# A change to a kernel

A Trainium2 kernel in raw Bass. Each change is traced through the code before it is run; then its result is given, and at the end why.

## The inputs

From the reference program:

~~~python
D_MODEL = 1024
BATCH = 1
SEQ = 256
DEPTH = 1
CHUNK = 64
CONV_DIM = D_MODEL
CONV_WIDTH = 31
GLA_HEADS = 4
GLA_DK = D_MODEL // 2
GLA_DV = D_MODEL
GLA_HK = GLA_DK // GLA_HEADS
GLA_HV = GLA_DV // GLA_HEADS
GATE_RANK = 16
GATE_TAU = 16.0
N_GROUPS = 8
EXPERTS_PER_GROUP = 8
N_EXPERTS = N_GROUPS * EXPERTS_PER_GROUP
TOP_K = 2
D_EXPERT = D_MODEL // 2
MOE_BLOCK = 128
LN_EPS = 1e-5
RMS_EPS = 1e-6
DEEPNORM_ALPHA = (2.0 * DEPTH) ** 0.25
DEEPNORM_BETA = (8.0 * DEPTH) ** -0.25
IN_SPLITS = (CONV_DIM, CONV_DIM, GLA_DK, GLA_DK, GLA_DV, GLA_DV, GATE_RANK, D_MODEL, D_MODEL)
D_IN_PROJ = sum(IN_SPLITS)
PLE_DIM = 256
EPS = 1e-6
LRU_WIDTH = 1024
LRU_BLOCKS = 8
LRU_BLOCK = LRU_WIDTH // LRU_BLOCKS
LRU_CONV = 4
LRU_C = 8.0
N_HEADS = 8
HEAD_DIM = 128
N_KV_HEADS = 2
GROUP = N_HEADS // N_KV_HEADS
ATTN_WIDTH = N_HEADS * HEAD_DIM
KV_WIDTH = N_KV_HEADS * HEAD_DIM
IDX_HEADS = 8
IDX_DIM = 64
TOPK_MAX = 256
Q_BLOCK = 128
N_BUCKETS = 32
MAX_DISTANCE = 128
D_FF = 3072
def setup_inputs(seed=0):
    out = dict(first_inputs(seed))
    for name, value in second_inputs(seed + 1).items():
        if name != "x":
            out[name + "_2"] = value
    return out
def setup_inputs(seed=0):
    import zlib
    import numpy as np
    out = dict(_drawn_inputs(seed))
    spreads = {}
    factors = {'b_in': 3.885,
     'conv_b': 3.681,
     'conv_ln_g': 2.86,
     'conv_ln_b': 5.34,
     'b_conv_out': 4.132,
     'b_gate_up': 3.554,
     'gla_norm_g': 3.708,
     'b_router_group': 6.873,
     'b_router_expert': 7.423,
     'lru_conv_b_2': 4.165,
     'lru_ba_2': 64.0,
     'lru_bx_2': 43.147,
     'q_norm_2': 8.0,
     'k_norm_2': 8.0,
     'ffn_conv_b_2': 8.0,
     'ple_norm_2': 7.568}
    for name, (base, spread) in spreads.items():
        noise = np.random.default_rng([zlib.crc32(name.encode()), seed]).standard_normal(out[name].shape)
        drawn = base * np.exp(spread * noise) if base else spread * noise
        out[name] = __import__('jax').numpy.asarray(drawn.astype(out[name].dtype))
    for name, factor in factors.items():
        out[name] = (out[name] * factor).astype(out[name].dtype)
    return out
~~~

## The kernel

This version passes the check below. Parts that the changes do not touch are left out, as marked.

~~~python
from contextlib import ExitStack
import numpy as np
import concourse.bass as bass
from concourse import mybir
ALU = mybir.AluOpType
ACT = mybir.ActivationFunctionType
F32 = mybir.dt.float32
F32R = mybir.dt.float32r
I32 = mybir.dt.int32
U32 = mybir.dt.uint32
AX_X = mybir.AxisListType.X
P = 128
T = 256
TT = T // P
D = 1024
DC = D // P
UNIT = 4096
RING = 6
V_LAGS = (2, 4)
KEY_LAGS = (6, 11, 16)
GLU_LAG, GATE_LAG = 13, 26
STREAM = 4
ALPHA = 2.0 ** 0.25
CONV_W = 31
CHUNK = 64
NCH = T // CHUNK
H1, HK, HV = 4, 128, 256
RANK = 16
TAU = 16.0
NG, EPG = 8, 8
NE = NG * EPG
SMALL_LOADS = 7
CONSTS = 9
CAP = 32
ROUNDS = T // CAP
PACK = 4
GROUPS = NE // PACK
UPG = 12
ALL_UNITS = GROUPS * UPG
NH, NKV, HD = 8, 2, 128
QPK = NH // NKV
IH, ID = 8, 64
TOPK = 64
NB, MAXD = 32, 128
LRU_W = 4
FF = 3072
FFC = FF // P
FFN_W = 3
PLE = 256
FILL = -1.0e38
TAKEN = -3.0e38
HIDE = -1.0e30
COLS = {}
# ... lines 54 to 61 left out
NCOLS = _n
# ... lines 63 to 95 left out
FEW = 6
def _bank_table():
    table, uses, turn_ = {}, [0] * 8, list(range(FEW))
    for name in TASKS1 + TASKS2:
        b = turn_.pop(0)
        turn_.append(b)
        table[name] = (b, uses[b])
        uses[b] += 1
        if name == "csum":
            turn_ = list(range(FEW, 8)) + turn_
    return table
BANK = _bank_table()
# ... lines 108 to 114 left out
UNITS = (UNITS1, UNITS2)
SPLIT = (UNITS1[1:], [n for n in UNITS2 if n not in ("li3", "pp1_1")])
assert len(UNITS1) % STREAM == 0
def by_rows(name):
    return name[:2] in ("v0", "v1", "dn", "pg", "mo") or name[:3] == "mix"
def build(nc, a, out):
    with ExitStack() as ctx:
        def sb(name, shape, dt=F32):
            return ctx.enter_context(nc.sbuf_tensor(name, shape, dt))
        sems = {}
        def S(name):
            if name not in sems:
                sems[name] = ctx.enter_context(nc.semaphore(name))
            return sems[name]
        banks = [ctx.enter_context(nc.psum_tensor(f"bank{i}", [P, 512], F32)) for i in range(8)]
        shapes = {"ring": [P, RING, UNIT], "slab": [P, 11, 2048], "rows": [P, 3, D]}
        with ExitStack() as names:
            parts = {name: names.enter_context(nc.sbuf_tensor(f"{name}_parts", shape, F32R))
# ... lines 133 to 138 left out
        ident = sb("ident", [P, P])
        alphas = sb("alphas", [P, P])
        ones = sb("ones", [P, P])
        before = sb("before", [P, P])
# ... lines 143 to 155 left out
        bias_dram = nc.dram_tensor("bias_scratch", (NH, 512), F32, kind="Internal").ap()
        def col(name, i=0):
            return cols[:, COLS[name] + i:COLS[name] + i + 1]
        def chan(s):
            return slab[:, s, :].rearrange("p (c t) -> p c t", c=DC)
        def tok(s):
            return slab[:, s, :].rearrange("p (t d) -> p t d", t=TT)
        def half(s, h):
            return slab[:, s, 1024 * h:1024 * h + 1024].rearrange("p (c t) -> p c t", c=4)
# ... lines 165 to 198 left out
        gate_bank, up_bank, low_bank, high_bank = turn_[4:8]
        def states(n, h):
            s, at = ((10, 1024), (4, 0), (4, 1024), (7, 1024))[n]
            return slab[:, s, at + HV * h:at + HV * h + HV]
        kiwi_high = slab[:, 4, 512:512 + DC * 136]
        slotted = slab[:, 5, 896:1024]
        def indexer_head(j, m):
            return 4 * (j // 2) + j % 2 + 2 * m
        def bank(task):
            return banks[BANK[task][0]]
        def take_bank(task):
            b, use = BANK[task]
            if use:
                nc.tensor.wait_ge(S(f"bank_read{b}"), use)
            return bank(task)
        def full(ins, task):
            ins.then_inc(S(f"bank_full{BANK[task][0]}"), 1)
        def wait_full(eng, task):
            b, use = BANK[task]
            eng.wait_ge(S(f"bank_full{b}"), use + 1)
            return bank(task)
        def read(ins, task):
            ins.then_inc(S(f"bank_read{BANK[task][0]}"), 1)
        def wait_read(eng, *tasks):
            for task in tasks:
                b, use = BANK[task]
                eng.wait_ge(S(f"bank_read{b}"), use + 1)
        def home(n):
            return (0, 1, "spare0", "spare1", 2, 3, 4, 5)[n] if n < 8 else (n + 4) % RING
        def unit_place(k, n=None):
            at = home(k + UPG if n is None else n)
            return spare[int(at[-1])] if isinstance(at, str) else ring[:, at, :]
        def wait_expert(eng, k, group, first):
            if first and k < 8:
                at = home(k)
                eng.wait_ge(S(f"{at}_landed" if isinstance(at, str) else f"expert_landed{at}"), 16)
            else:
                eng.wait_ge(S(f"expert_landed{(k + 4) % RING}"), 16 * (2 * group + (k - 8) // RING + 2))
        def wait_used(eng, name):
            if "/" in name:
                eng.wait_ge(S("down_used"), 2 * int(name[2]) + int(name[-1]))
            else:
                wait_full(eng, name)
        def wait_landed(eng, part, name):
            n = UNITS[part].index(name)
            eng.wait_ge(S(f"unit_landed{n % STREAM}"), 16 * (part * (len(UNITS1) // STREAM) + n // STREAM + 1))
        def split_count(part, name):
            return 2 * (part * len(SPLIT[0]) + SPLIT[part].index(name)) + part
        KIWI_COUNT = 2 * len(SPLIT[0])
        def halves(part, name):
            slot_, high = ring[:, UNITS[part].index(name) % STREAM, :], ring[:, STREAM + SPLIT[part].index(name) % 2, :]
            if by_rows(name):
                return [tuple(x[:, 2048 * h:2048 * h + 2048] for x in (slot_, high)) for h in range(2)]
            return [tuple(x.rearrange("p (c n) -> p c n", c=DC)[:, :, 256 * h:256 * h + 256] for x in (slot_, high))
                    for h in range(2)]
        def r32(ap):
            return bass.AP(parts[ap.tensor.name], ap.offset, ap.ap)
# ... lines 256 to 266 left out
        def _(sp):
            sp.dma_start(slab[:, 0, :], a["xT"]).then_inc(S("xt_landed"), 16)
            for n, name in enumerate(UNITS1):
                if n >= STREAM:
                    wait_used(sp, UNITS1[n - STREAM])
                if name == "yc3":
                    wait_full(sp, "csq")
                    sp.dma_start(tok(2), a["x"].rearrange("o (t p) d -> p (o t) d", p=P)).then_inc(S("x_landed"), 16)
                    wait_read(sp, "v0_1", "v1_1")
                    sp.dma_start(rows[:, 0, :], a["ln1_b"].partition_broadcast(P)).then_inc(S("ln1b_landed"), 16)
# ... lines 277 to 286 left out
            def expert_unit(group, k, place, landed):
                name, quarter = ("w1", "w3", "w2")[k // 4], k % 4
                four = bass.ds(PACK * group, PACK) if not isinstance(group, int) else slice(PACK * group, PACK * group + PACK)
                rows_ = 2 if k < 8 else 1
                src = a[name][four].rearrange("e (p c) n -> p e c n", p=P)[:, :, rows_ * quarter:rows_ * quarter + rows_, :]
                sp.dma_start(place.rearrange("p (e c n) -> p e c n", e=PACK, c=rows_), src).then_inc(S(landed), 16)
            def early(n):
                at = home(n)
                expert_unit(0, n, unit_place(n, n), f"{at}_landed" if isinstance(at, str) else f"expert_landed{at}")
            def stream_group(group, number, first=0):
                for k in range(first, UPG):
                    sp.wait_ge(S("unit_used"), UPG * number + k - 5)
                    at = (k + 4) % RING
                    expert_unit(group, k, ring[:, at, :], f"expert_landed{at}")
# ... lines 301 to 346 left out
        def _(pool):
            g = nc.gpsimd
            g.memset(ident[:], 0.0).then_inc(S("consts_begun"), 1)
            g.memset(alphas[:], 0.0).then_inc(S("consts_begun"), 1)
            g.memset(before[:], 1.0).then_inc(S("consts_begun"), 1)
# ... lines 352 to 377 left out
            def weights_low(part, *names):
                for name in names:
                    for h, (w, high) in enumerate(halves(part, name)):
                        pool.wait_ge(S("high_ready"), split_count(part, name) + h + 1)
                        g.tensor_tensor(r32(w), w, r32(high), ALU.subtract).then_inc(S("low_ready"), 1)
            weights_low(0, *SPLIT[0])
            pool.wait_ge(S("x1_ready"), TT)
            pool.dma_start(rows[:, 1, :], a["ln2_g"].partition_broadcast(P)).then_inc(S("ln2_landed"), 16)
            pool.dma_start(rows[:, 2, :], a["ln2_b"].partition_broadcast(P)).then_inc(S("ln2_landed"), 16)
# ... lines 387 to 410 left out
        def _(pe):
            mm = nc.tensor.matmul
            units = [0, 0]
            def unit(part=0, cols_=512):
                name = UNITS[part][units[part]]
                s = units[part] % STREAM
                units[part] += 1
                w = ring[:, s, :].rearrange("p (c n) -> p c n", n=cols_)
                if name not in SPLIT[part]:
                    wait_landed(pe, part, name)
                    return w
                high = ring[:, STREAM + SPLIT[part].index(name) % 2, :].rearrange("p (c n) -> p c n", n=cols_)
                return high, w, split_count(part, name)
            def products(out_, w, x, swap, wcol, xcol, half_, start=True, stop=True,
                         arrive=None):
                def one(wp, xp, first, last):
                    l, r = (xp, wp) if swap else (wp, xp)
                    return mm(out_, l, r, start=start and first, stop=stop and last)
# ... lines 429 to 448 left out
                return ins
            def chan_major(w, x, tasks, arrive=None):
                for i, task in enumerate(tasks):
                    o = take_bank(task)
                    for m in range(2):
                        f = P * (2 * i + m)
                        last = products(o[:, T * m:T * m + T], w, x, False, slice(f, f + P), slice(0, T), i,
                                        arrive=None if i + m else arrive)
                    full(last, task)
            def token_major(w, x, tasks):
                for t, task in enumerate(tasks):
                    o = take_bank(task)
                    full(products(o[:], w, x, True, slice(0, 512), slice(P * t, P * t + P), None), task)
            def tile_by_tile(ws, x, pre, arrive=None):
                for t in range(TT):
                    for u, w in enumerate(ws):
                        o = take_bank(f"{pre}{u}_{t}")
                        last = products(o[:], w, x, True, slice(0, 512), slice(P * t, P * t + P), None,
                                        arrive=None if t + u else arrive)
                        full(last, f"{pre}{u}_{t}")
            def as_counted(name):
                return {2 * j: lambda j=j: pe.wait_ge(S(name), j + 1) for j in range(4)}
            def as_turned(x):
                return {4 * k: lambda k=k: wait_read(pe, f"{x}t{k}", f"{x}t{2 + k}") for k in range(2)}
            def turn(src, tasks, ready, done=0, tiles=(0, 1)):
                for t in tiles:
                    pe.wait_ge(S(ready), done + t + 1)
                    for k in range(2):
                        o = take_bank(tasks[2 * t + k])
                        for i in range(4):
                            c = 4 * k + i
                            last = nc.tensor.transpose(o[:, P * i:P * i + P], src[:, t, P * c:P * c + P], ident[:])
                        full(last, tasks[2 * t + k])
            xT = chan(0)
            pe.wait_ge(S("xt_landed"), 16)
            pe.wait_ge(S("first_half_landed"), 16)
            w = ring[:, 0, :].rearrange("p (c n) -> p c n", c=DC)
            chan_major(w, xT, ["g0"])
            w = unit()[:, :, 256:512]
            chan_major(w, xT, ["g1"])
            xTs = xt_parts
            pe.wait_ge(S("xt_high"), 1)
            pe.wait_ge(S("xt_low"), 1)
            chan_major(unit(), xTs, ["a0", "a1"])
            chan_major(unit(), xTs, ["g2", "g3"])
            chan_major(unit(), xTs, ["a2", "a3"])
            chan_major(unit(), xTs, ["k0", "k1"])
            pe.wait_ge(S("small_landed"), 16 * SMALL_LOADS)
            o = take_bank("fl")
            for c in range(DC):
                last = mm(o[0:RANK, 0:T], w_flr[:, c, :], xT[:, c, :], start=c == 0, stop=c == DC - 1)
            full(last, "fl")
            pe.wait_ge(S("small_landed"), 16 * SMALL_LOADS)
# ... lines 502 to 537 left out
            for h in range(H1):
                o = take_bank(f"o{h}")
                for m in range(2):
                    for n in range(NCH):
                        st = states(n, h)[:, P * m:P * m + P]
                        last = mm(o[:, T * m + CHUNK * n:T * m + CHUNK * n + CHUNK], st,
                                  half(7, 0)[:, h, CHUNK * n:CHUNK * n + CHUNK], start=True, stop=True)
                full(last, f"o{h}")
            chan_major(unit(), xTs, ["gb0", "gb1"])
            for j in range(2):
                pe.wait_ge(S("osq_ready"), 2 * j + 2)
                o = take_bank(f"osum{j}")
                for m in range(2):
                    h = 2 * j + m
                    for k in range(2):
                        last = mm(o[:, T * m:T * m + T], ones[:], chan(5)[:, 2 * h + k, :], start=k == 0, stop=k == 1)
                full(last, f"osum{j}")
            pe.wait_ge(S("consts_ready"), CONSTS)
            o = take_bank("csum")
            for c in range(DC):
                if c % 4 == 0:
                    pe.wait_ge(S("conv_tap"), (4 * CONV_W + 2) * (c // 4 + 1))
                last = mm(o[:, 0:T], ones[:], chan(3)[:, c, :], start=c == 0, stop=c == DC - 1)
            full(last, "csum")
            chan_major(unit(), xTs, ["gb2", "gb3"])
            o = take_bank("csq")
            pe.wait_ge(S("csq_ready"), 1)
            for c in range(DC):
                last = mm(o[:, 0:T], ones[:], chan(2)[:, c, :], start=c == 0, stop=c == DC - 1)
            full(last, "csq")
            pe.wait_ge(S("gla_low"), 1)
            chan_major(unit(), gla_parts, ["yg0", "yg1"])
            chan_major(unit(), gla_parts, ["yg2", "yg3"])
            pe.wait_ge(S("conv_low"), 1)
            chan_major(unit(), conv_parts, ["yc0", "yc1"])
            chan_major(unit(), conv_parts, ["yc2", "yc3"])
            tile_by_tile([unit(), unit()], merged_parts, "mix", arrive=as_counted("merged_low"))
            pe.wait_ge(S("small_landed"), 16 * SMALL_LOADS)
            for t in range(TT):
                turn(tok(0), [f"x1t{j}" for j in range(4)], "x1_ready", tiles=(t,))
                wait_read(pe, f"x1t{2 * t}", f"x1t{2 * t + 1}")
                if t == 0:
                    o = take_bank("lg")
                for c in range(DC):
                    last = mm(o[:, 128 * t:128 * t + 72], chan(1)[:, c, P * t:P * t + P], w_route[:, c, :],
                              start=c == 0, stop=c == DC - 1)
            full(last, "lg")
            wait_read(pe, *TASKS1[-8:-4])
            pe.wait_ge(S("consts_ready"), CONSTS)
            for t in range(TT):
                for hf in range(2):
                    mm(acc[t][hf][:], alphas[:], tok(0)[:, t, 512 * hf:512 * hf + 512], start=True, stop=False)
            pe.wait_ge(S("mask_ready"), 1)
            pe.wait_ge(S("consts_ready"), CONSTS)
            o = take_bank("pos")
            mm(o[:, 0:64], before[:], mask[:, 0, :], start=True, stop=True)
            mm(o[:, 64:128], before[:], mask[:, 1, :], start=True, stop=False)
            mm(o[:, 64:128], ones[:], mask[:, 0, :], start=False, stop=True)
            mm(o[:, 128:192], ones[:], mask[:, 0, :], start=True, stop=False)
            full(mm(o[:, 128:192], ones[:], mask[:, 1, :], start=False, stop=True), "pos")
            wait_read(pe, "pos", "lg")
            pe.wait_ge(S("x1_ready"), TT)
            def gather(number):
                pe.wait_ge(S("sel_ready"), number + 1)
                for c in range(DC):
                    b = (low_bank, high_bank)[c // 4]
                    for t in range(TT):
                        last = mm(b[:, P * (c % 4):P * (c % 4) + P], tok(0)[:, t, c::DC],
                                  sel[:, t, :, :].rearrange("p j s -> p (j s)"), start=t == 0, stop=t == 1)
                last.then_inc(S("xg_full"), 1)
            def gate_up(number, group_, w, first):
                b = (gate_bank, up_bank)[w]
                for quarter in range(4):
                    k = 4 * w + quarter
                    wait_expert(pe, k, number, first)
                    wt = unit_place(k, k if first else None).rearrange("p (e c n) -> p e c n", e=PACK, c=2)
                    for i in range(2):
                        c = 2 * quarter + i
                        for j in range(PACK):
                            last = mm(b[CAP * j:CAP * j + CAP, :], xg[:, c, CAP * j:CAP * j + CAP], wt[:, j, i, :],
                                      start=c == 0, stop=c == DC - 1, tile_position=(0, CAP * j))
                    last.then_inc(S("unit_used"), 1)
            def turn_hidden(number):
                pe.wait_ge(S("hid_ready"), number + 1)
                for m in range(4):
                    last = nc.tensor.transpose(gate_bank[:, P * m:P * m + P], hid[:, m::4], ident[:])
                last.then_inc(S("hid_t_full"), 1)
            def turn_spread(number):
                pe.wait_ge(S("selw_ready"), number + 1)
                for t in range(TT):
                    last = nc.tensor.transpose(up_bank[:, P * t:P * t + P],
                                               selw[:, t, :, :].rearrange("p j s -> p (j s)"), ident[:])
                last.then_inc(S("spread_full"), 1)
            def down(number, first):
                pe.wait_ge(S("hid_t_copied"), number + 1)
                for m in range(4):
                    wait_expert(pe, 8 + m, number, first)
                    wt = unit_place(8 + m, 8 + m if first else None).rearrange("p (e n) -> p e n", e=PACK)
                    for hf, b in enumerate((low_bank, high_bank)):
                        for j in range(PACK):
                            last = mm(b[CAP * j:CAP * j + CAP, :], hid_t[:, m, CAP * j:CAP * j + CAP],
                                      wt[:, j, 512 * hf:512 * hf + 512], start=m == 0, stop=m == 3,
                                      tile_position=(0, CAP * j))
                    last.then_inc(S("unit_used"), 1)
            def combine(number, ends=False, again=False):
                pe.wait_ge(S("spread_copied"), number + 1)
                pe.wait_ge(S("y0_copied"), number + 1)
                pe.wait_ge(S("y1_copied"), number + 1)
                for t in range(TT):
                    for hf in range(2):
                        last = mm(acc[t][hf][:], spread[:, P * t:P * t + P], y_sb[:, 512 * hf:512 * hf + 512],
                                  start=False, stop=ends, skip_group_check=again)
                last.then_inc(S("combined"), 1)
            def wait_xg(number):
                pe.wait_ge(S("xg0_copied"), number + 1)
                pe.wait_ge(S("xg1_copied"), number + 1)
            def group(number, first=False, final=False):
                wait_xg(number)
                gate_up(number, number, 0, first)
                if not first:
                    pe.wait_ge(S("spread_copied"), number)
                gate_up(number, number, 1, first)
                if not first:
                    combine(number - 1)
                if not final:
                    gather(number + 1)
                turn_hidden(number)
                turn_spread(number)
                if not final:
                    wait_xg(number + 1)
                down(number, first)
            pe.wait_ge(S("consts_ready"), CONSTS)
            gather(0)
            group(0, first=True)
            with pe.Fori(1, GROUPS - 1) as it:
                group(it)
            group(GROUPS - 1, final=True)
            combine(GROUPS - 1, ends=True)
            more = pe.value_load(over[0:1, 0:1], min_val=0, max_val=1)
            with pe.If(more > 0):
                with pe.Fori(1, ROUNDS) as r:
                    with pe.Fori(0, GROUPS) as it:
                        n = r * GROUPS + it
                        pe.wait_ge(S("y0_copied"), n)
                        pe.wait_ge(S("y1_copied"), n)
                        gather(n)
                        wait_xg(n)
                        gate_up(n, it, 0, False)
                        gate_up(n, it, 1, False)
                        turn_hidden(n)
                        turn_spread(n)
                        down(n, False)
                        combine(n, again=True)
            turn(tok(1), [f"x2t{j}" for j in range(4)], "xn_ready")
            xn = xn_parts
            pe.wait_ge(S("small2_landed"), 48)
            kiwi_parts = (kiwi_high.rearrange("p (c n) -> p c n", c=DC),
                          slab[:, 6, 0:DC * 136].rearrange("p (c n) -> p c n", c=DC), KIWI_COUNT)
            o = take_bank("kiwi_k")
            full(products(o[:, 0:T], kiwi_parts, xn, False, slice(0, P), slice(0, T), 0,
                          arrive=as_turned("x2")), "kiwi_k")
            o = take_bank("kiwi_w")
            for t in range(TT):
                last = products(o[:, 8 * t:8 * t + 8], kiwi_parts, xn, True, slice(P, P + 8), slice(P * t, P * t + P), 0)
            full(last, "kiwi_w")
            o = take_bank("relb")
            full(mm(o[0:NH, 0:511], slab[0:NB, 9, 0:NH], slab[0:NB, 9, 16:16 + 511], start=True, stop=True), "relb")
            chan_major(unit(1), xn, ["lx0", "lx1"])
            chan_major(unit(1), xn, ["lx2", "lx3"])
            chan_major(unit(1), xn, ["lg_0", "lg_1"])
            chan_major(unit(1), xn, ["lg_2", "lg_3"])
            w = unit(1)
            chan_major(w, xn, ["kk"])
            o = take_bank("vv")
            for t in range(TT):
                last = products(o[:, T * t:T * t + T], w, xn, True, slice(256, 512), slice(P * t, P * t + P), 1)
            full(last, "vv")
            chan_major(unit(1), xn, ["qi0", "qi1"])
            wait_read(pe, "kiwi_k", "qi0", "qi1")
            for t in range(TT):
                n = P * (t + 1)
                for j in range(4):
                    o = take_bank(f"dots{t}_{j}")
                    for m in range(2):
                        h = indexer_head(j, m)
# ... lines 723 to 751 left out
            for t in range(TT):
                n = P * (t + 1)
                for j in range(4):
                    o = take_bank(f"log{t}_{j}")
                    for m in range(2):
                        h = 2 * j + m
                        last = mm(o[:, T * m:T * m + n], chan(9)[:, h, P * t:P * t + P], kT[:, h // QPK, 0:n],
                                  start=True, stop=True)
                    full(last, f"log{t}_{j}")
            chan_major(unit(1), lru_parts, ["ya2", "ya3"])
            for t in range(TT):
                pe.wait_ge(S("probs_ready"), t + 1)
                for s in range(t + 1):
                    for k in range(2):
                        o = take_bank(f"pt{t}_{s}_{k}")
                        for m in range(4):
                            last = nc.tensor.transpose(o[:, P * m:P * m + P], lgt[:, 4 * k + m, P * s:P * s + P],
                                                       ident[:])
                        full(last, f"pt{t}_{s}_{k}")
                wait_read(pe, *[f"pt{t}_{s}_{k}" for s in range(t + 1) for k in range(2)])
                for k in range(2):
                    o = take_bank(f"pv{t}_{k}")
                    for s in range(t + 1):
                        last = mm(o[:, 0:512], v2[:, s, HD * k:HD * k + HD],
                                  prob_t[:, s, 4 * k:4 * k + 4, :].rearrange("p h t -> p (h t)"),
                                  start=s == 0, stop=s == t)
                    full(last, f"pv{t}_{k}")
                chan_major(unit(1), xn, [f"gd{2 * t}", f"gd{2 * t + 1}"])
            pe.wait_ge(S("att_low"), 2)
            chan_major(unit(1), att_parts, ["yb0", "yb1"])
            chan_major(unit(1), att_parts, ["yb2", "yb3"])
            tile_by_tile([unit(1), unit(1)], merged2_parts, "mo", arrive=as_counted("merged2_low"))
            turn(tok(4), [f"x3t{j}" for j in range(4)], "xn_ready", TT)
            for i in range(6):
                chan_major(unit(1), xn, [f"fg{i}_0", f"fg{i}_1"], arrive=None if i else as_turned("x3"))
                chan_major(unit(1), xn, [f"fu{i}_0", f"fu{i}_1"])
            for u in range(2):
                o = [take_bank(f"dn{u}_{t}") for t in range(TT)]
                for k in range(3):
                    if u == 0:
                        pe.wait_ge(S("hid_low"), 2 * k + 2)
                    w = unit(1)
                    x = [part[:, DC * k:DC * k + DC, :] for part in hid_parts]
                    for t in range(TT):
                        last = products(o[t][:], w, x, True, slice(0, 512), slice(P * t, P * t + P), None,
                                        start=k == 0, stop=k == 2)
                        if k == 2:
                            full(last, f"dn{u}_{t}")
                    if k < 2:
                        last.then_inc(S("down_used"), 1)
            pe.wait_ge(S("p_landed"), 16)
            w = unit(1, 1024)
            pT = rows[:, 2, 0:512].rearrange("p (c t) -> p c t", c=2)
            for u in range(2):
                for t in range(TT):
                    o = take_bank(f"pp{u}_{t}")
                    for c in range(2):
                        last = mm(o[:], pT[:, c, P * t:P * t + P], w[:, c, 512 * u:512 * u + 512],
                                  start=c == 0, stop=c == 1)
                    full(last, f"pp{u}_{t}")
            turn(tok(4), [f"x4t{j}" for j in range(4)], "xn_ready", 2 * TT)
            tile_by_tile([unit(1), unit(1)], xn, "pg", arrive=as_turned("x4"))
        @block.scalar
        def _(act):
            A = nc.scalar.activation
            def per_chunk(tasks, dst, func, bias=None, scale=1.0, first=0):
                for i, task in enumerate(tasks):
                    o = wait_full(act, task)
                    for m in range(2):
                        c = first + 2 * i + m
                        b = col(bias, c) if bias else 0.0
                        ins = A(dst[:, c, :], o[:, T * m:T * m + T], func, bias=b, scale=scale)
                    read(ins, task)
            def weights_high(part, *names):
                for name in names:
                    k = SPLIT[part].index(name)
                    wait_landed(act, part, name)
                    if k >= 2:
                        wait_used(act, SPLIT[part][k - 2])
                    for w, high in halves(part, name):
                        A(r32(high), w, ACT.Copy).then_inc(S("high_ready"), 1)
            act.wait_ge(S("xt_landed"), 16)
# ... lines 834 to 913 left out
            for j in range(4):
                t, k = divmod(j, 2)
                o = wait_full(act, f"x1t{j}")
                read(A(chan(1)[:, 4 * k:4 * k + 4, P * t:P * t + P], o[:].rearrange("p (c n) -> p c n", c=4), ACT.Copy),
                     f"x1t{j}")
# ... lines 919 to 924 left out
            def take_xg(number):
                act.wait_ge(S("xg_full"), number + 1)
                A(slab[:, 1, 0:512], low_bank[:], ACT.Copy).then_inc(S("xg0_copied"), 1)
            def silu_gate(number):
                act.wait_ge(S("unit_used"), UPG * number + 4)
                A(silu_sb, gate_bank[:], ACT.Silu).then_inc(S("silu_ready"), 1)
            def take_hidden(number):
                act.wait_ge(S("hid_t_full"), number + 1)
                A(slab[:, 1, 1536:2048], gate_bank[:], ACT.Copy).then_inc(S("hid_t_copied"), 1)
            def take_y(number):
                act.wait_ge(S("unit_used"), UPG * number + UPG)
                A(y_sb[:, 0:512], low_bank[:], ACT.Copy).then_inc(S("y0_copied"), 1)
            wait_read(act, "lg")
            wait_read(act, "pos")
            take_xg(0)
# ... lines 940 to 961 left out
            for t in range(TT):
                act.wait_ge(S("ln_stats"), TT + t + 1)
                A(small[:, 46 + t:47 + t], small[:, 43 + 2 * t:44 + 2 * t], ACT.Sqrt, bias=eps_ln[:]
                  ).then_inc(S("ln_std"), 1)
            def rms_tile(t, dst, done, at):
                A(tok(dst)[:, t, :], tok(10)[:, t, :], ACT.Square, accum_out=small[:, at + t:at + t + 1]
                  ).then_inc(S("rms_sum"), 1)
                act.wait_ge(S("rms_sum"), done + t + 1)
                A(small[:, at + 2 + t:at + 3 + t], small[:, at + t:at + t + 1], ACT.Sqrt, bias=eps_rms[:],
                  scale=1.0 / D).then_inc(S("rms_root"), 1)
                act.wait_ge(S("rms_inverse"), done + t + 1)
                A(tok(dst)[:, t, :], tok(10)[:, t, :], ACT.Copy, scale=small[:, at + 2 + t:at + 3 + t]
                  ).then_inc(S("xn_ready"), 1)
            for t in range(TT):
                act.wait_ge(S("x2_ready"), t + 1)
                rms_tile(t, 1, 0, 50)
            def take_turned(tasks, gain):
                for i, task in enumerate(tasks):
                    o = wait_full(act, task)
                    t, k = divmod(i, 2)
                    for m in range(4):
                        ins = A(r32(chan(0)[:, 4 * k + m, P * t:P * t + P]), o[:, P * m:P * m + P], ACT.Copy,
                                scale=col(gain, 4 * k + m))
                    ins.then_inc(S("xn_high"), 1)
# ... lines 986 to 988 left out
            weights_high(1, "lx3")
            o = wait_full(act, "kiwi_k")
            read(A(kiT, o[:, 0:T], ACT.Copy), "kiwi_k")
            o = wait_full(act, "kiwi_w")
            read(A(slab[:, 8, 1792:1808], o[:, 0:16], ACT.Copy, scale=IH ** -0.5), "kiwi_w")
            o = wait_full(act, "relb")
# ... lines 995 to 997 left out
            def load_bias(t):
                src = bass.AP(bias_dram.tensor, bias_dram.offset + P * t, [[1, P], [512, NH], [1, T]])
                act.dma_start(slab[:, 2, :].rearrange("p (h j) -> p h j", h=NH), src
                              ).then_inc(S("bias_landed"), 16)
# ... lines 1002 to 1138 left out
        def _(dve):
            v = nc.vector
            stt, ts, tt = v.scalar_tensor_tensor, v.tensor_scalar, v.tensor_tensor
            def glu_input(js):
                for j in js:
                    wait_read(dve, f"g{j}")
                    o = wait_full(dve, f"a{j}")
                    for m in range(2):
                        c = 2 * j + m
                        ins = stt(chan(2)[:, c, :], o[:, T * m:T * m + T], col("b_conv_a", c), chan(1)[:, c, :],
                                  ALU.add, ALU.mult)
                    read(ins, f"a{j}")
                wait_read(dve, *[f"a{j}" for j in js])
            def long_conv(half_, base, between):
# ... lines 1153 to 1156 left out
                for lag in range(CONV_W):
                    j = CONV_W - 1 - lag
                    for c, sum_ in zip(chunks, sums):
# ... lines 1160 to 1162 left out
                        else:
                            dve.wait_ge(S(done), base + n - 3)
                            out_ = dst[:, c, lag:T] if lag == CONV_W - 1 else sum_[:, lag:T]
                            ins = stt(out_, src[:, c, 0:T - lag], wc, sum_[:, lag:T], ALU.mult, ALU.add)
                        ins.then_inc(S(done), 1)
                        n += 1
                    if lag in between:
                        between[lag]()
                for i in range(2):
                    c = 4 * half_ + 2 * i
                    v.tensor_copy(dst[:, c:c + 2, 0:CONV_W - 1],
                                  banks[FEW + i][:].rearrange("p (m t) -> p m t", m=2)[:, :, 0:CONV_W - 1]
                                  ).then_inc(S(done), 1)
                    n += 1
                dve.wait_ge(S(done), base + n)
                return base + n
            def causal_conv(src, dst, w, width, bias, chunks, done, base, between=None):
                n = 0
                for j in reversed(range(width)):
                    lag = width - 1 - j
                    for i, (cs, cd, cw) in enumerate(chunks):
# ... lines 1184 to 1186 left out
                        else:
                            dve.wait_ge(S(done), base + n - len(chunks) + 1)
                            ins = stt(dst[:, cd, lag:T], src[:, cs, 0:T - lag], wc, dst[:, cd, lag:T],
                                      ALU.mult, ALU.add)
                        n += 1
                        ins.then_inc(S(done), 1)
                    if between and lag in between:
                        between[lag]()
                dve.wait_ge(S(done), base + n)
                return base + n
            def low_part(full_, high, low):
                return tt(r32(low), full_, r32(high), ALU.subtract)
            dve.wait_ge(S("xt_high"), 1)
            low_part(slab[:, 0, :], slab[:, 8, :], slab[:, 9, :]).then_inc(S("xt_low"), 1)
            def take_v(u):
                dve.wait_ge(S("small_landed"), 16 * SMALL_LOADS)
                for t in range(TT):
                    o = wait_full(dve, f"v{u}_{t}")
                    read(tt(tok(6)[:, t, 512 * u:512 * u + 512], o[:], rows[:, 0, 512 * u:512 * u + 512], ALU.add),
                         f"v{u}_{t}")
# ... lines 1207 to 1209 left out
            def gate_negabs():
                wait_read(dve, "z0", "z1")
                stt(la, z, -1.0, z, ALU.mult, ALU.min).then_inc(S("negabs_ready"), 1)
# ... lines 1213 to 1224 left out
            def decay_keys():
                dve.wait_ge(S("decay_ready"), 1)
                wait_read(dve, "k0", "k1")
                tt(half(5, 0), half(4, 0), la, ALU.mult).then_inc(S("kdec_ready"), 1)
            def turned_keys():
                for t in range(TT):
                    o = wait_full(dve, f"kdt{t}")
                    read(v.tensor_copy(slab[:, 5, 1024 + 512 * t:1536 + 512 * t], o[:]), f"kdt{t}")
# ... lines 1233 to 1305 left out
            dve.wait_ge(S("x_scaled"), TT)
            def layer_norm(src, dst, t, g, b, at, std_at, done):
                k = done + t
                st = small[:, 160 + 12 * t:172 + 12 * t].rearrange("p (a b) -> p a b", a=2)
                for u in range(2):
                    v.bn_stats(st[:, u, :], src[u]).then_inc(S("ln_bn"), 1)
                dve.wait_ge(S("ln_bn"), 2 * k + 2)
                v.bn_aggr(small[:, at + 2 * t:at + 2 * t + 2], st).then_inc(S("ln_stats"), 1)
# ... lines 1314 to 1326 left out
            for t in range(TT):
# ... lines 1328 to 1331 left out
                wait_read(dve, f"mix0_{t}", f"mix1_{t}")
                layer_norm([x[:, t, 0:512], x[:, t, 512:1024]], tok(0), t, rows[:, 2, :], rows[:, 0, :], 16, 20, 0).then_inc(S("x1_ready"), 1)
            dve.wait_ge(S("x1_ready"), TT)
            dve.wait_ge(S("small_landed"), 16 * SMALL_LOADS)
            o = wait_full(dve, "lg")
            for t in range(TT):
                ins = tt(logit[:, t, :], o[:, 128 * t:128 * t + 72], b_route[:], ALU.add)
            read(ins, "lg")
            wait_read(dve, "lg")
            dve.wait_ge(S("consts_ready"), CONSTS)
            for t in range(TT):
# ... lines 1343 to 1411 left out
            def choose(f, number):
                m = meta_store[:, bass.ds(f, 1), :] if not isinstance(f, int) else meta_store[:, f:f + 1, :]
                v.tensor_copy(slab[:, 3, 512:528], m.rearrange("p a b -> p (a b)")).then_inc(S("metaf_ready"), 1)
                dve.wait_ge(S("metaf_ready"), number + 1)
                tt(sel, slots[:].rearrange("p (a j s) -> p a j s", a=1, j=PACK).broadcast_to([P, TT, PACK, CAP]),
                   meta_f[:, 0:2, :].rearrange("p t (j a) -> p t j a", a=1).broadcast_to([P, TT, PACK, CAP]),
                   ALU.is_equal).then_inc(S("sel_ready"), 1)
            def weigh(number):
                dve.wait_ge(S("sel_ready"), number + 1)
                tt(selw, sel, meta_f[:, 2:4, :].rearrange("p t (j a) -> p t j a", a=1).broadcast_to([P, TT, PACK, CAP]),
                   ALU.mult).then_inc(S("selw_ready"), 1)
            def take_xg(number):
                dve.wait_ge(S("xg_full"), number + 1)
                v.tensor_copy(slab[:, 1, 512:1024], high_bank[:]).then_inc(S("xg1_copied"), 1)
            def hidden(number):
                dve.wait_ge(S("silu_ready"), number + 1)
                dve.wait_ge(S("unit_used"), UPG * number + 8)
                tt(hid, silu_sb, up_bank[:], ALU.mult).then_inc(S("hid_ready"), 1)
            def take_spread(number):
                dve.wait_ge(S("spread_full"), number + 1)
                v.tensor_copy(spread, up_bank[:, 0:256]).then_inc(S("spread_copied"), 1)
            def take_y(number):
                dve.wait_ge(S("unit_used"), UPG * number + UPG)
                v.tensor_copy(y_sb[:, 512:1024], high_bank[:]).then_inc(S("y1_copied"), 1)
# ... lines 1436 to 1470 left out
            for t in range(TT):
                layer_norm([acc[t][hf][:] for hf in range(2)], tok(10), t, rows[:, 1, :], rows[:, 2, :], 42, 46, TT
                           ).then_inc(S("x2_ready"), 1)
            def rms_inverses(done, at):
                for t in range(TT):
                    dve.wait_ge(S("rms_root"), done + t + 1)
                    rs = small[:, at + 2 + t:at + 3 + t]
                    v.reciprocal(rs, rs).then_inc(S("rms_inverse"), 1)
            def low_turned(tasks, gain, done):
                for i, task in enumerate(tasks):
                    o = wait_full(dve, task)
                    dve.wait_ge(S("xn_high"), done + i + 1)
                    t, k = divmod(i, 2)
                    for m in range(4):
                        c = 4 * k + m
                        ins = stt(r32(xn_parts[1][:, c, P * t:P * t + P]), o[:, P * m:P * m + P], col(gain, c),
                                  r32(xn_parts[0][:, c, P * t:P * t + P]), ALU.mult, ALU.subtract)
                    read(ins, task)
# ... lines 1489 to 1517 left out
            for j in range(4):
                wait_read(dve, f"lx{j}")
                causal_conv(chan(1), chan(2), "lru_w", LRU_W, "lru_b", [(2 * j + m,) * 3 for m in range(2)],
                            "lru_tap", 2 * LRU_W * j)
            wait_read(dve, "kiwi_w")
            steps = 0
            for t in range(TT):
# ... lines 1525 to 1589 left out
            def take_lru(js):
                for j in js:
                    wait_read(dve, f"gc{j}")
                    o = wait_full(dve, f"ya{j}")
                    m3 = slab[:, 3, 512 * j:512 * j + 512]
                    read(tt(m3, o[:], m3, ALU.mult), f"ya{j}")
# ... lines 1596 to 1640 left out
            def residual(pre, by_tile):
                for i in range(2):
                    for j in range(2):
                        u, t = (j, i) if by_tile else (i, j)
                        o = wait_full(dve, f"{pre}{u}_{t}")
                        xs = tok(10)[:, t, 512 * u:512 * u + 512]
                        read(tt(xs, xs, o[:], ALU.add), f"{pre}{u}_{t}")
# ... lines 1648 to 1650 left out
            def hidden_low(i):
                dve.wait_ge(S("hid_high"), i + 1)
                tt(r32(hid_parts[1][:, 4 * i:4 * i + 4, :]), half(5, i % 2), r32(hT[:, 4 * i:4 * i + 4, :]),
                   ALU.subtract).then_inc(S("hid_low"), 1)
# ... lines 1655 to 1677 left out
            for t in range(TT):
                for u in range(2):
                    wait_read(dve, f"pg{u}_{t}", f"pp{u}_{t}")
                    gate = tok(4)[:, t, 512 * u:512 * u + 512]
                    tt(gate, gate, tok(5)[:, t, 512 * u:512 * u + 512], ALU.mult).then_inc(S("ple_step"), 1)
                    dve.wait_ge(S("ple_step"), 2 * t + u + 1)
                    xs = tok(10)[:, t, 512 * u:512 * u + 512]
                    tt(xs, xs, gate, ALU.add).then_inc(S("out_ready"), 1)
def _bucket_rows():
    dist = np.maximum(np.arange(511) - (T - 1), 0)
    exact = NB // 2
    far = exact + (np.log(np.maximum(dist, 1).astype(np.float32) / exact) / np.float32(np.log(MAXD / exact))
                   * (NB - exact)).astype(np.int32)
    bucket = np.where(dist < exact, dist, np.minimum(far, NB - 1))
    return (np.arange(NB)[:, None] == bucket[None, :]).astype(np.float32)
def _unit(w):
    return w.reshape(-1, P, w.shape[1]).transpose(1, 0, 2).reshape(P, -1)
# ... lines 1695 to 1700 left out
    def two(w):
        return [w[:, 0:512], w[:, 512:1024]]
# ... lines 1703 to 1707 left out
    lx, lg, q2, k2, v2, qi, ki, wi, gc, gd = (w2[:, at[j]:at[j + 1]] for j in range(10))
# ... lines 1709 to 1725 left out
    def per_channel(x):
        return x.reshape(-1, P).T
    cols = np.zeros((P, NCOLS), np.float32)
    def put(name, x):
        cols[:x.shape[0], COLS[name]:COLS[name] + x.shape[1]] = x
# ... lines 1731 to 1755 left out
def kernel(**inputs):
    import concourse.bacc as bacc
    from concourse.bass_utils import run_bass_kernel_spmd
    nc = bacc.Bacc("TRN2", target_bir_lowering=False, num_devices=1)
    arrays, aps = {}, {}
    for name, x in _layout(inputs).items():
        x = np.ascontiguousarray(x)
        arrays[f"in_{name}"] = x
        aps[name] = nc.dram_tensor(f"in_{name}", x.shape, mybir.dt.from_np(x.dtype), kind="ExternalInput").ap()
    out = nc.dram_tensor("out", (1, T, D), F32, kind="ExternalOutput").ap()
    build(nc, aps, out)
    return run_bass_kernel_spmd(nc, [arrays], core_ids=[0]).results[0]["out"]
~~~

## The check

Each version is built for the chip and then run in the instruction-level simulator with its race detector on. The run must end, and the outputs must be finite and agree with the reference within bounds. A version can fail by a data race, a semaphore race, a deadlock, NaN or inf, wrong values, a read of memory that it has not written, or a refusal by the build. The simulator fills memory that was never written with NaN and refuses most reads of bytes that still belong to an earlier tile. The race detector takes semaphore waits and drains, with what follows from them, as order. Queue order serves between TensorE's matmuls and transposes, except in the row-tile case below; on another engine it does not order a compute instruction's write after an earlier compute instruction's read, whatever the distance. It also counts as data races, when nothing orders them, two engines on one PSUM bank and 32-partition quadrant, reads included; two matmuls from different row tiles of one tiling mode into one bank and quadrant; and two Pool instructions in which different Q7 cores both read or both write the same 16 partitions, the cores being counted from each operand's start partition. A wait on an engine's compute instruction covers its earlier compute instructions. Most reads of SBUF or PSUM bytes last written under another tensor's name are refused, padding included.

## Change 1, to the kernel above

~~~diff
--- before.py
+++ after.py
@@ -470,8 +470,14 @@
                 return {2 * j: lambda j=j: pe.wait_ge(S(name), j + 1) for j in range(4)}
             def as_turned(x):
                 return {4 * k: lambda k=k: wait_read(pe, f"{x}t{k}", f"{x}t{2 + k}") for k in range(2)}
-            def turn(src, tasks, ready, done=0, tiles=(0, 1)):
+            def keep_busy(task, n):
+                o = take_bank(task)
+                for _ in range(n):
+                    mm(o[:, 384:512], ident[:], ident[:], start=True, stop=True)
+            def turn(src, tasks, ready, done=0, tiles=(0, 1), fill=(0, 0)):
                 for t in tiles:
+                    if fill[t]:
+                        keep_busy(tasks[2 * t], fill[t])
                     pe.wait_ge(S(ready), done + t + 1)
                     for k in range(2):
                         o = take_bank(tasks[2 * t + k])
@@ -565,6 +571,7 @@
             for c in range(DC):
                 last = mm(o[:, 0:T], ones[:], chan(2)[:, c, :], start=c == 0, stop=c == DC - 1)
             full(last, "csq")
+            keep_busy("yg0", 24)
             pe.wait_ge(S("gla_low"), 1)
             chan_major(unit(), gla_parts, ["yg0", "yg1"])
             chan_major(unit(), gla_parts, ["yg2", "yg3"])
@@ -574,7 +581,9 @@
             tile_by_tile([unit(), unit()], merged_parts, "mix", arrive=as_counted("merged_low"))
             pe.wait_ge(S("small_landed"), 16 * SMALL_LOADS)
             for t in range(TT):
-                turn(tok(0), [f"x1t{j}" for j in range(4)], "x1_ready", tiles=(t,))
+                turn(tok(0), [f"x1t{j}" for j in range(4)], "x1_ready", tiles=(t,), fill=(0, 4))
+                if t == 0:
+                    keep_busy("lg", 10)
                 wait_read(pe, f"x1t{2 * t}", f"x1t{2 * t + 1}")
                 if t == 0:
                     o = take_bank("lg")
@@ -667,6 +676,8 @@
                     wait_xg(number + 1)
                 down(number, first)
             pe.wait_ge(S("consts_ready"), CONSTS)
+            for _ in range(6):
+                mm(low_bank[:, 384:512], ident[:], ident[:], start=True, stop=True)
             gather(0)
             group(0, first=True)
             with pe.Fori(1, GROUPS - 1) as it:
@@ -688,8 +699,9 @@
                         turn_spread(n)
                         down(n, False)
                         combine(n, again=True)
-            turn(tok(1), [f"x2t{j}" for j in range(4)], "xn_ready")
+            turn(tok(1), [f"x2t{j}" for j in range(4)], "xn_ready", fill=(44, 3))
             xn = xn_parts
+            keep_busy("kiwi_k", 9)
             pe.wait_ge(S("small2_landed"), 48)
             kiwi_parts = (kiwi_high.rearrange("p (c n) -> p c n", c=DC),
                           slab[:, 6, 0:DC * 136].rearrange("p (c n) -> p c n", c=DC), KIWI_COUNT)
@@ -781,7 +793,8 @@
             chan_major(unit(1), att_parts, ["yb0", "yb1"])
             chan_major(unit(1), att_parts, ["yb2", "yb3"])
             tile_by_tile([unit(1), unit(1)], merged2_parts, "mo", arrive=as_counted("merged2_low"))
-            turn(tok(4), [f"x3t{j}" for j in range(4)], "xn_ready", TT)
+            turn(tok(4), [f"x3t{j}" for j in range(4)], "xn_ready", TT, fill=(8, 6))
+            keep_busy("fg0_0", 9)
             for i in range(6):
                 chan_major(unit(1), xn, [f"fg{i}_0", f"fg{i}_1"], arrive=None if i else as_turned("x3"))
                 chan_major(unit(1), xn, [f"fu{i}_0", f"fu{i}_1"])
@@ -809,7 +822,8 @@
                         last = mm(o[:], pT[:, c, P * t:P * t + P], w[:, c, 512 * u:512 * u + 512],
                                   start=c == 0, stop=c == 1)
                     full(last, f"pp{u}_{t}")
-            turn(tok(4), [f"x4t{j}" for j in range(4)], "xn_ready", 2 * TT)
+            turn(tok(4), [f"x4t{j}" for j in range(4)], "xn_ready", 2 * TT, fill=(6, 6))
+            keep_busy("pg0_0", 9)
             tile_by_tile([unit(1), unit(1)], xn, "pg", arrive=as_turned("x4"))
         @block.scalar
         def _(act):
~~~

### Trace

1. The diff, hunk by hunk.
 - Hunk 1: `keep_busy(task, n)` calls `take_bank(task)` and writes `n` matmuls of `ident` by `ident` to columns 384:512 of that bank, with no increment. `turn` gains `fill`, and the fill runs before `pe.wait_ge(S(ready), done + t + 1)`.
 - Hunk 2: 24 fillers in the bank of `yg0`.
 - Hunk 3: 4 fillers in the bank of `x1t2`, 10 in the bank of `lg`.
 - Hunk 4: 6 fillers in `low_bank` before `gather(0)`.
 - Hunk 5: 44 fillers in the bank of `x2t0`, 3 in that of `x2t2`, 9 in that of `kiwi_k`.
 - Hunk 6: 8 and 6 in `x3t0` and `x3t2`, 9 in `fg0_0`.
 - Hunk 7: 6 and 6 in `x4t0` and `x4t2`, 9 in `pg0_0`.

2. Legality. `ident[:]` is fp32 [128,128] in SBUF and the output is [128,128] fp32, 512 bytes inside one 2 KiB bank. K, M and N are 128. Each filler has `start=True, stop=True`. This closes as legal.

3. Is `ident` complete at the first filler? Before `csum` the PE executes `pe.wait_ge(S("consts_ready"), CONSTS)`, ahead of `keep_busy("yg0", 24)`. The PE keeps that observation for all later fillers. Closed.

4. Does calling `take_bank` twice upset a count? It only waits on `bank_read{b} >= use`; increments come from `full` and `read`, which the fillers do not call. The second call meets the same threshold. No semaphore value changes.

5. Do the fillers damage accumulation bits? By the Trainium skill's PSUM page, a start matmul clears the bits of the whole bank on the quadrants it writes, and the data elsewhere stays. The ordinary tasks begin their own groups with start after the fillers. `lg` has none of its groups open when its 10 fillers run at t=0, and its results are in columns 0:72 and 128:200. Closed for those.

6. `yg0`. After `csum` the rotation becomes banks 6 and 7 followed by the six others. Banks 6 and 7 hold the convolution sums, and `csum` waits for the `conv_tap` counts including the final copies. The filler waits for the last reader of its bank by `take_bank`, as `chan_major` would. Between the filler and the first real `yg0` matmul there is only the wait `gla_low`. No new cycle: the moved wait crosses no PE product.

7. `x1t2` and `lg`. The fillers move `take_bank` ahead of `x1_ready >= 2`, respectively ahead of the reads of `x1t0` and `x1t1`. Previous occupants of both banks are earlier tasks released by `read`, so the bank counter covers them. The eight-way rotation keeps `x1t2` off the bank of `lg`. Closed, no deadlock either, since only waits were crossed.

8. Hunk 4. `low_bank` is in `turn_[4:8]`. Before it stand `wait_read(pe, "pos", "lg")` and the earlier waits on the `x1t` reads. `acc` has open groups (start without stop), but the live banks of the MoE stage must be distinct from `low_bank`. `gather` then starts its own groups. Closed.

9. Hunk 5 is different, because `acc` is used outside the `bank_read` bookkeeping. Which banks are `acc`? The assignment is in omitted lines, so printed uses must tell.
 - Before the first write to `acc` stands `wait_read(pe, *TASKS1[-8:-4])`. Before the gather banks are reused stands `wait_read(pe, "pos", "lg")`.
 - `acc` is written before `pos` is taken and must survive `pos`; `lg` may still be being read by DVE. So `acc` excludes both, and the explicit wait fits the banks of `TASKS1[-8:-4]`.
 - The other four are `turn_[4:8]`: `gate_bank, up_bank, low_bank, high_bank`, the banks of the last four tasks.

10. Which bank has `x2t0`? `_bank_table` pops the front and appends it. From `csum` on, all eight banks rotate, and far more than eight tasks follow. The last eight TASKS1 tasks thus hold eight distinct banks, and the first task of TASKS2 takes the bank of `TASKS1[-8]`. The PE's first TASKS2 use is `x2t0`. `_tasks` is partly left out, but with that order `x2t0..x2t3` take the four `acc` banks, and `kiwi_k` takes the first MoE bank.

11. Who last used that bank? `combine(GROUPS - 1, ends=True)` is the final matmul into `acc[t][hf]`, 512 columns each, incrementing `combined`. DVE then runs `layer_norm([acc[t][hf][:] for hf in range(2)], tok(10), t, ...)`, whose `v.bn_stats(st[:, u, :], src[u])` reads all 512 columns. No `read(...)` is attached, so `bank_read{b}` does not cover it.

12. What ordered the old transposes after that read? `pe.wait_ge(S("xn_ready"), 1)` follows the chain: DVE `x2_ready`, ScalarE `act.wait_ge(S("x2_ready"), t + 1)`, then `rms_tile`'s `xn_ready`. `take_bank("x2t0")` waits only for a reader from TASKS1, met before the MoE stage.

13. The new order on the PE: `combine`, `value_load(over)`, the `If` with `more` at 0 or 1, then `keep_busy("x2t0", 44)`, and only afterwards `xn_ready >= 1`. Does any of these wait for `layer_norm`? `combine` waits `spread_copied`, `y0_copied`, `y1_copied`, all earlier than the last sum. `value_load` reads `over`, which the visible code relates to overflow, not to the norm. Nothing orders filler write against the DVE read.

14. Result in columns 384:512 of the first `acc` bank: the PE writes the identity product while DVE starts on the same bank, all four quadrants. The PSUM page says a TensorE write and a VectorE read of one bank and quadrant at once collide. If the filler lands first, tokens 0..127 also lose 128 channels of x2. `keep_busy("x2t2", 3)` repeats this before `xn_ready >= 2`: `xn_ready >= 1` shows only tile 0's normalisation done.

15. The rest. `kiwi_k` comes after both `xn_ready` waits, and its bank's MoE readers were awaited through `hid_t_copied`. `x3t`, `fg0_0`, `x4t` and `pg0_0` use banks whose occupants release through `read`; their `take_bank` suffices.

16. Weighing. Every filler but those of the `x2t` tasks is covered by the bank counter or a named wait. The `x2t0` fillers overwrite an accumulator bank with no wait on its DVE reader. This is met on every schedule as an unordered pair; wrong values would be the companion effect. The remaining doubt is the unseen assignment of `acc` and the order of TASKS2. The forecast is a data race on the PSUM bank.

Verdict before the run: it fails with a data race (chance of passing: 9 in 100).

### Result

The version failed with a data race.

~~~text
PsumBankConflict: PSUM bank conflict (core 0): DVE READ(bank1) and the earlier PE WRITE(bank1) both use PSUM bank 1, partitions 0-31, and nothing orders them: the earlier instruction is PE instruction #3800 and engine DVE is only synchronized with PE instructions through #3793.
Prior Instruction I-3460 :  PE Matmult out=[dt.float32@bank1_set+384:[[512, 128], [1, 128]]] in=[dt.float32@ident_set:[[128, 128], [1, 128]], dt.float32@ident_set:[[128, 128], [1, 128]]] start_tensor_calc=True stop_tensor_calc=True tile_size=(128, 128) tile_position=(0, 0) 
Current Instruction I-9199 : DVE BNStats wait:S[ln2_landed]>=32 out=[dt.float32@small_set+160:[[192, 128], [1, 6]]] in=[dt.float32@bank1_set:[[512, 128], [1, 512]]]  update:S[ln_bn]++1
~~~

## Trying a fix

Step 14 found this: prior instruction I-3460, PE #3800, is an `x2t0` filler in bank1 columns 384:512; I-9199 is `layer_norm`'s `v.bn_stats` reading all 512. DVE knows PE only through #3793. Both `x2t` fills need an idle bank; `low_bank` is released by `y0_copied`.

~~~diff
--- before.py
+++ after.py
@@ -471,12 +471,12 @@
             def as_turned(x):
                 return {4 * k: lambda k=k: wait_read(pe, f"{x}t{k}", f"{x}t{2 + k}") for k in range(2)}
-            def keep_busy(task, n):
-                o = take_bank(task)
+            def keep_busy(task, n, idle=None):
+                o = take_bank(task) if idle is None else idle
                 for _ in range(n):
                     mm(o[:, 384:512], ident[:], ident[:], start=True, stop=True)
-            def turn(src, tasks, ready, done=0, tiles=(0, 1), fill=(0, 0)):
+            def turn(src, tasks, ready, done=0, tiles=(0, 1), fill=(0, 0), idle=None):
                 for t in tiles:
                     if fill[t]:
-                        keep_busy(tasks[2 * t], fill[t])
+                        keep_busy(tasks[2 * t], fill[t], idle)
                     pe.wait_ge(S(ready), done + t + 1)
                     for k in range(2):
@@ -700,5 +700,5 @@
                         down(n, False)
                         combine(n, again=True)
-            turn(tok(1), [f"x2t{j}" for j in range(4)], "xn_ready", fill=(44, 3))
+            turn(tok(1), [f"x2t{j}" for j in range(4)], "xn_ready", fill=(44, 3), idle=low_bank)
             xn = xn_parts
             keep_busy("kiwi_k", 9)
~~~

The 44 and 3 fillers still precede their `xn_ready` waits, but write `low_bank`, whose last reader is ScalarE's `take_y`; the final `combine`, in either branch, has waited for `y0_copied`. The transposes keep their old order after `bn_stats`, and no count changes. The next task there starts a fresh group. The risk is an unseen reader of `low_bank`, or another filler whose fault the first message hid; both seem small. Chance of passing: 89 in 100.

The patched version passed the check.

The run confirms that the detector finds no conflict once both fills use `low_bank`; it does not test either fill alone, and the patched version was not run on a chip. The patch cures the fault, adds no wait and keeps all fillers. "Both `x2t` fills need an idle bank" is false: only the `x2t0` fill did. That the next task in `low_bank` starts a fresh group rests partly on left-out lines.

## Why change 1 failed

The deciding rule is that two engines may not use one PSUM bank and quadrant without order, reads included. It stands in the check's description and on the Trainium skill's PSUM page, which reports an error and wrong read data when such accesses coincide.

Before the change `xn_ready` stood ahead of the first write. It follows `rms_inverse`, which DVE increments after both `layer_norm` calls. A chip can be harmed.

The trace in hindsight. Steps 11 to 13 decided it: the DVE read carries no `read(...)`, and the 44 fillers precede `xn_ready`.

Step 14 is false where it says `keep_busy("x2t2", 3)` "repeats this". `xn_ready >= 1` needs `rms_inverse >= 1`, and `rms_inverses` is defined, hence called, after the DVE loop over both tiles. A wait on it covers the earlier `layer_norm` reads of tile 1 too. Step 12's chain left that link out, and the try took over the claim.

Steps 9, 10 and 15 inferred banks from left-out assignments. The message bears out that `x2t0` shares an accumulator bank. It is `acc[0][0]`, as the `BNStats` writes `small` at 160, which is `t` = 0 and `u` = 0; the `kiwi_k` mapping stays inferred, although the patched version passed. Step 6's "only the wait `gla_low`" cannot be read off the print either: `unit()` hands `products` a split count, and the lines that use it are left out. The bank order does not turn on it.

To carry over. When filler matmuls are moved ahead of a ready wait, check whether that wait was the only order after another engine's accesses to the bank, reads or writes, that the bank counter does not record, such as the reads of a long-lived accumulator.
